# A change to a kernel

A Trainium2 kernel in raw Bass. Each change is traced through the code before it is run; then its result is given, and at the end why.

## The inputs

From the reference program:

~~~python
D_MODEL = 1024
BATCH = 1
SEQ = 512
DEPTH = 2
DEC_BATCH = 8
DEC_SEQ = 8
PAST_LEN = 4096
PAGE_SIZE = 128
N_MIXERS = 2
N_A_LAYERS = (DEPTH + 1) // 2
N_B_LAYERS = DEPTH // 2
HEAD_SIZE = 64
RWKV_HEADS = D_MODEL // HEAD_SIZE
DECAY_LORA = 64
AAA_LORA = 64
GATE_LORA = 128
GN_EPS = 6.4e-4
CONV_WIDTH = 31
LN_EPS = 1e-5
N_KEYS = 128
N_EXPERTS = N_KEYS * N_KEYS
PEER_HEADS = 8
PEER_TOPK = 16
PEER_DQ = 256
PEER_DK_HALF = PEER_DQ // 2
PEER_BLOCK = 128
RMS_EPS = 1e-6
kernel_name = "rwkv7_conformerconv_peer_hybrid_step"
_drawn_inputs = setup_inputs
def setup_inputs(seed: int = 0) -> dict:
    key = jax.random.key(seed)
    ks = iter(jax.random.split(key, 64))
    f32 = jnp.float32
    nrm = lambda shape, scale: jax.random.normal(next(ks), shape, f32) * scale
    D, A, Bn = D_MODEL, N_A_LAYERS, N_B_LAYERS
    H, N = RWKV_HEADS, HEAD_SIZE
    return {
        "x_prompt": nrm((BATCH, SEQ, D), 1.0),
        "x_sample": nrm((DEC_BATCH, DEC_SEQ, D), 1.0),
        "state_wkv": nrm((A, DEC_BATCH, H, N, N), 0.5),
        "state_shift": nrm((A, DEC_BATCH, D), 1.0),
        "state_conv": nrm((Bn, DEC_BATCH, CONV_WIDTH - 1, D), 0.5),
        "rwkv_mu": jax.random.uniform(next(ks), (A, 6, D), f32),
        "rwkv_w_rkv": nrm((A, 3, D, D), D ** -0.5),
        "rwkv_w0": nrm((A, D), 0.5) - 1.0,
        "rwkv_w1": nrm((A, D, DECAY_LORA), D ** -0.5),
        "rwkv_w2": nrm((A, DECAY_LORA, D), 0.5 * DECAY_LORA ** -0.5),
        "rwkv_a0": nrm((A, D), 0.1),
        "rwkv_a1": nrm((A, D, AAA_LORA), D ** -0.5),
        "rwkv_a2": nrm((A, AAA_LORA, D), 0.5 * AAA_LORA ** -0.5),
        "rwkv_g1": nrm((A, D, GATE_LORA), D ** -0.5),
        "rwkv_g2": nrm((A, GATE_LORA, D), GATE_LORA ** -0.5),
        "rwkv_k_k": 0.85 + nrm((A, D), 0.05),
        "rwkv_k_a": 1.0 + nrm((A, D), 0.05),
        "rwkv_r_k": nrm((A, H, N), 0.1),
        "rwkv_ln_w": 1.0 + nrm((A, D), 0.05),
        "rwkv_ln_b": nrm((A, D), 0.01),
        "rwkv_w_o": nrm((A, D, D), D ** -0.5),
        "conv_w_pw1": nrm((Bn, D, 2 * D), D ** -0.5),
        "conv_b_pw1": nrm((Bn, 2 * D), 0.01),
        "conv_w_dw": nrm((Bn, CONV_WIDTH, D), CONV_WIDTH ** -0.5),
        "conv_b_dw": nrm((Bn, D), 0.01),
        "conv_ln_g": 1.0 + nrm((Bn, D), 0.05),
        "conv_ln_b": nrm((Bn, D), 0.01),
        "conv_w_pw2": nrm((Bn, D, D), D ** -0.5),
        "conv_b_pw2": nrm((Bn, D), 0.01),
        "norm_mix": 1.0 + nrm((DEPTH, D), 0.05),
        "norm_ffn": 1.0 + nrm((DEPTH, D), 0.05),
        "peer_w_q": nrm((DEPTH, D, PEER_HEADS * PEER_DQ), D ** -0.5),
        "peer_sub_keys": nrm((DEPTH, PEER_HEADS, 2, N_KEYS, PEER_DK_HALF), PEER_DK_HALF ** -0.5),
        "peer_u": nrm((DEPTH, N_EXPERTS, D), D ** -0.5),
        "peer_v": nrm((DEPTH, N_EXPERTS, D), PEER_HEADS ** -0.5),
        "norm_final": 1.0 + nrm((D,), 0.05),
    }
def setup_inputs(seed=0):
    import zlib
    import numpy as np
    out = dict(_drawn_inputs(seed))
    spreads = {}
    factors = {'rwkv_ln_b': 2.774,
     'conv_b_pw1': 4.516,
     'conv_b_dw': 3.308,
     'conv_ln_b': 4.989,
     'conv_b_pw2': 3.636}
    for name, (base, spread) in spreads.items():
        noise = np.random.default_rng([zlib.crc32(name.encode()), seed]).standard_normal(out[name].shape)
        drawn = base * np.exp(spread * noise) if base else spread * noise
        out[name] = __import__('jax').numpy.asarray(drawn.astype(out[name].dtype))
    for name, factor in factors.items():
        out[name] = (out[name] * factor).astype(out[name].dtype)
    return out
~~~

## The kernel

This version passes the check below. Parts that the changes do not touch are left out, as marked.

~~~python
import concourse.bass as bass
from concourse import mybir
from contextlib import ExitStack
import numpy as np
F32 = mybir.dt.float32
U32 = mybir.dt.uint32
ALU = mybir.AluOpType
ACT = mybir.ActivationFunctionType
AX = mybir.AxisListType
P = 128
D = 1024
C = D // P
T = 512
SB, ST = 8, 8
NS = SB * ST
N = T + NS
HALF = N // 2
NB = T // P
HD = 64
# ... lines 20 to 24 left out
LEVELS = 7
SLEVELS = 3
LOWEST = -3.0e38
(MU0, W0, A0, K_K, K_A, R_K, LN_W, LN_B, B_PA, B_PG, B_DW, CLN_G, CLN_B, B_P2,
 NMIX0, NMIX1, NFFN0, NFFN1, NFIN, TAP0) = (0, 6, 7, 8, 9, 10, 11, 12, 13, 14, 15, 16, 17, 18,
# ... lines 30 to 44 stand in the diff
        return self.sem
class Region:
    def __init__(self, tensor, at=0):
        self.tensor, self.at = tensor, at
    def cut(self, *shape, parts=P, dtype=F32):
        n = int(np.prod(shape))
        view = self.tensor[0:parts, self.at:self.at + n]
        self.at += n
        assert self.at <= self.tensor.shape[1], (self.at, self.tensor.shape)
        if dtype != F32:
            view = view.bitcast(dtype)
        if len(shape) == 2:
            view = view.rearrange("p (a b) -> p a b", b=shape[1])
        if len(shape) == 3:
            view = view.rearrange("p (a b c) -> p a b c", b=shape[1], c=shape[2])
        return view
def halves(view):
    return view.rearrange("p (a b) -> p a b", b=HALF)
def of_banks(psum, bank, parts=slice(0, P)):
    return psum[parts, bank:bank + 2, 0:HALF]
def unsq(view, axis, n):
    return view.unsqueeze(axis).to_broadcast(list(view.shape[:axis]) + [n] + list(view.shape[axis:]))
def rmsnorm(nc, K, gain, out, store=None):
    n = K.name()
    act_s = Steps(K.sem(f"{n}_act"), [f"square{c}" for c in range(C)] + ["root"])
    pe_s = Steps(K.sem(f"{n}_pe"), [f"summed{c}" for c in range(C)])
    dve_s = Steps(K.sem(f"{n}_dve"), [f"scaled{c}" for c in range(C)])
    stored = K.sem(f"{n}_stored")
    sq = [K.small[:, 0:N], K.small[:, N:2 * N]]
    root, inv = K.small[:, 2 * N:3 * N], K.small[:, 3 * N:4 * N]
    with nc.Block() as block:
        @block.scalar
        def _(act):
            for c in range(C):
                if c >= 2:
                    act.wait_ge(pe_s.sem, pe_s.value(f"summed{c - 2}"))
                act.activation(sq[c % 2], K.x[:, c, :], ACT.Square).then_inc(act_s.at(f"square{c}"), 1)
            act.wait_ge(pe_s.sem, pe_s.value(f"summed{C - 1}"))
            act.activation(halves(root), of_banks(K.ps, 0), ACT.Sqrt,
                                      bias=K.eps[:, 0:1], scale=1.0 / D).then_inc(act_s.at("root"), 1)
# ... lines 85 to 102 left out
        def _(sp):
            if store is not None:
                for c in range(C):
                    sp.wait_ge(dve_s.sem, dve_s.value(f"scaled{c}"))
                    sp.dma_start(store[:, c, :], out[:, c, :]).then_inc(stored, 16)
                sp.wait_ge(stored, 16 * C)
def linear_into_x(nc, K, weights, src, bias=None):
    n = K.name()
    loaded = [K.sem(f"{n}_w{j}") for j in range(2)]
    pe_s = Steps(K.sem(f"{n}_pe"), ["product0", "product1"])
    dve_s = Steps(K.sem(f"{n}_dve"), ["added0", "added1"], start=1)
    with nc.Block() as block:
        @block.sync
        def _(sp):
            for j in range(2):
                sp.dma_start(K.w[j], weights[j]).then_inc(loaded[j], 16)
            with sp.Fori(1, C // 2) as i:
                for j in range(2):
                    sp.wait_ge(pe_s.sem, i * 2 + (j - 1))
                    sp.dma_start(K.w[j], weights[bass.ds(i * 2 + j, 1)].squeeze(0)).then_inc(loaded[j], 16)
        @block.tensor
        def _(pe):
            with pe.Fori(0, C // 2) as i:
                for j in range(2):
                    pe.wait_ge(dve_s.sem, dve_s.all_before(i))
# ... lines 128 to 135 left out
        def _(dve):
            dve_s.begin(dve)
            with dve.Fori(0, C // 2) as i:
                for j in range(2):
                    dve.wait_ge(pe_s.sem, pe_s.value(f"product{j}", i))
                    dst = K.x[:, bass.ds(i * 2 + j, 1), :].squeeze(1).rearrange("p (a b) -> p a b", b=HALF)
                    add = K.bias_cols[:, j:j + 1] if bias is not None else 0.0
# ... lines 143 to 147 left out
def load_constants(nc, K, I):
    loaded = K.sem("constants_loaded")
    with nc.Block() as block:
        @block.sync
        def _(sp):
            pairs = [(K.x, I["x"]), (K.par, I["par"]), (K.cst, I["cst"]), (K.level, I["level"])]
            for dst, src in pairs:
                sp.dma_start(dst, src).then_inc(loaded, 16)
# ... lines 156 to 160 left out
def time_mix_inputs(nc, K, I, h, xx, xm, hid_wa, hid_g):
    n = "mix"
    low, shift = K.low, K.shift
    loaded = K.sem(f"{n}_loaded")
    stored, rows_ready = K.sem(f"{n}_stored"), K.sem(f"{n}_rows_ready")
    new_shift = K.new_shift
    mixes = [f"mixed{m}_{k}" for m in (3, 4, 5) for k in range(C)]
    dve_s = Steps(K.sem(f"{n}_dve"), mixes)
    pe_s = Steps(K.sem(f"{n}_pe"), [f"used{m}_{k}" for m in (3, 4, 5) for k in range(C)])
    tmp = [K.small[:, 0:N], K.small[:, N:2 * N]]
    with nc.Block() as block:
        @block.sync
        def _(sp):
            sp.dma_start(low, I["low1"]).then_inc(loaded, 16)
            sp.dma_start(shift, I["shift"]).then_inc(loaded, 16)
            sp.wait_ge(rows_ready, 1)
            sp.dma_start(I["o_shift"], new_shift).then_inc(stored, 16)
            sp.wait_ge(stored, 16)
        @block.vector
        def _(dve):
# ... lines 181 to 189 left out
            for m in (3, 4, 5):
                for k in range(C):
                    if q >= 2:
                        dve.wait_ge(pe_s.sem, q - 1)
                    dve.scalar_tensor_tensor(out=tmp[q % 2], in0=xx[:, k, :],
                                                        scalar=K.par[:, MU0 + m, k:k + 1], in1=h[:, k, :],
                                                        op0=ALU.mult, op1=ALU.add).then_inc(dve_s.at(f"mixed{m}_{k}"), 1)
# ... lines 197 to 216 left out
        def _(act):
# ... lines 218 to 224 left out
            act.activation(halves(hid_wa[64:P, :]), of_banks(K.ps, 2, slice(64, P)), ACT.Copy)
            act.wait_ge(pe_s.sem, pe_s.value(f"used5_{C - 1}"))
            act.activation(halves(hid_g), of_banks(K.ps, 4), ACT.Sigmoid)
def wkv(nc, K, I, xm, y_out, hid_wa, hid_g, R):
    f = lambda: R.cut(N)
    dead_at = R.at
    r_s, k_s, sg, sq, kk, cum, lprev, kf = f(), f(), f(), f(), f(), f(), f(), f()
    av_at = R.at
    av, v_s, g_s, nrm = f(), f(), f(), f()
    e_pos, e_neg = f(), f()
    prev_at = R.at
    e_prev, at, bt, kt, rt, bon = f(), f(), f(), f(), f(), f()
# ... lines 237 to 243 stand in the diff
    l_at = R.at
    L, LT, X, XT = (R.cut(2, NB, P) for _ in range(4))
    g_at = R.at
    G, RB, RK = (R.cut(2, NB, P) for _ in range(3))
    Q0 = Region(K.arena, dead_at)
    co, coT, y1, y2 = ([Q0.cut(NB, P) for _ in range(2)] for _ in range(4))
    assert Q0.at <= av_at
    state = R.cut(P)
# ... lines 252 to 255 left out
    Q = Region(K.arena, R.at)
    s_state = Q.cut(SB, P)
# ... lines 258 to 260 left out
    sy1, sy2 = Q2.cut(2, NS, parts=NS), Q2.cut(2, NS, parts=NS)
    rT, rT2 = Q2.cut(NS), Q2.cut(NS)
    sr_tok, su_tok = Q2.cut(P, parts=NS), Q2.cut(P, parts=NS)
    Q3 = Region(K.arena, g_at)
    u_exp, v_exp = Q3.cut(SB, P, parts=NS), Q3.cut(SB, P, parts=NS)
# ... lines 266 to 289 stand in the diff
                  + ["level0"]
                  + [f"{x}{l}_{e}" for l in range(1, LEVELS) for x in ("XT", "X")[::both(l)] for e in range(2)]
# ... lines 292 to 328 stand in the diff
            def project(src, w, bank, name):
                for h in range(2):
                    for k in range(C):
                        last = pe.matmul(ps[:, bank + h, 0:HALF], w[:, k, :], src[:, k, h * HALF:(h + 1) * HALF],
                                         start=k == 0, stop=k == C - 1)
                last.then_inc(pe_s.at(name), 1)
            def expand(w, src, bank, name):
                for h in range(2):
# ... lines 337 to 378 stand in the diff
                        last.then_inc(pe_s.at(f"gram_{name}{e}"), 1)
                pe.wait_ge(dve_s.sem, dve_s.value("level0", i))
                for l in range(1, LEVELS):
                    for e in range(2):
# ... lines 383 to 412 left out
                for b in range(NB):
                    t = slice(b * P, (b + 1) * P)
                    if b:
                        pe.wait_ge(dve_s.sem, dve_s.value(f"state{b - 1}", i))
# ... lines 417 to 436 left out
                pe.wait_ge(dve_s.sem, dve_s.value(f"state{NB - 1}", i))
# ... lines 438 to 448 left out
                for l in range(1, SLEVELS):
# ... lines 450 to 456 left out
                    last.then_inc(pe_s.at(f"s_y{l}"), 1)
                    pe.wait_ge(act_s.sem, act_s.value(f"s_y{l}", i))
# ... lines 459 to 465 left out
                pe.wait_ge(state_loaded, i * 32 + 32)
# ... lines 467 to 475 left out
                last.then_inc(pe_s.at("s_RT"), 1)
                pe.wait_ge(dve_s.sem, dve_s.value("s_RT", i))
                pe.nop(nofuse=True)
                pe.transpose(ps[0:NS, 0, 0:P], rT, K.ident).then_inc(pe_s.at("s_R"), 1)
                pe.wait_ge(act_s.sem, act_s.value("s_R", i))
                pe.nop(nofuse=True)
                for e in range(2):
                    q = slice(64 * e, 64 * e + 64)
                    last = pe.matmul(ps[0:NS, 1, q], sXT[:, e, :], sr_tok[:, q], start=True, stop=True)
                last.then_inc(pe_s.at("s_U"), 1)
                pe.wait_ge(act_s.sem, act_s.value("s_U", i))
                pe.nop(nofuse=True)
                for e in range(2):
                    q = slice(64 * e, 64 * e + 64)
# ... lines 490 to 535 stand in the diff
                        act.activation(dst[:, e], ps[:, bank, :].rearrange("p (b f) -> p b f", f=P), ACT.Copy).then_inc(act_s.at(f"gram_{name}{e}"), 1)
                for l in range(1, LEVELS):
                    for j, (name, dst) in enumerate((("y1", y1), ("y2", y2))[::both(l)]):
                        for e in range(2):
                            act.wait_ge(pe_s.sem, pe_s.value(f"{name}{l}_{e}", i))
                            if l > 1:
                                act.wait_ge(pe_s.sem, pe_s.value(f"{('dXT', 'dX')[j]}{l - 1}_{e}", i))
                            act.activation(dst[e], ps[:, 4 * e + j, :].rearrange("p (b f) -> p b f", f=P),
                                                      ACT.Copy).then_inc(act_s.at(f"{name}{l}_{e}"), 1)
                for b in range(NB):
                    act.wait_ge(pe_s.sem, pe_s.value(f"R{b}", i))
                    act.activation(r_tok, ps[:, 0, 0:P], ACT.Copy).then_inc(act_s.at(f"R{b}"), 1)
                    act.wait_ge(pe_s.sem, pe_s.value(f"U{b}", i))
                    act.activation(u_tok, ps[:, 1, 0:P], ACT.Copy).then_inc(act_s.at(f"U{b}"), 1)
                act.wait_ge(pe_s.sem, pe_s.value(f"Y{NB - 1}", i))
                act.activation(y_s[:, 0:T], ps[:, 3, :], ACT.Copy).then_inc(act_s.at("Y"), 1)
                act.wait_ge(dve_s.sem, dve_s.value(f"state{NB - 1}", i))
                act.wait_ge(pe_s.sem, pe_s.value("s_tok", i))
                act.activation(stok, ps[0:NS, 4, 0:3 * P].rearrange("p (j f) -> p j f", f=P), ACT.Copy).then_inc(act_s.at("s_tok"), 1)
                for l in range(1, SLEVELS):
                    act.wait_ge(pe_s.sem, pe_s.value(f"s_y{l}", i))
                    if l > 1:
                        act.wait_ge(pe_s.sem, pe_s.value(f"s_d{l - 1}", i))
                    act.activation(sy1, ps[0:NS, 0, 0:2 * NS].rearrange("p (e f) -> p e f", f=NS), ACT.Copy)
                    act.activation(sy2, ps[0:NS, 0, 2 * NS:4 * NS].rearrange("p (e f) -> p e f", f=NS),
                                              ACT.Copy).then_inc(act_s.at(f"s_y{l}"), 1)
                act.wait_ge(pe_s.sem, pe_s.value("s_R", i))
                act.activation(sr_tok, ps[0:NS, 0, 0:P], ACT.Copy).then_inc(act_s.at("s_R"), 1)
                act.wait_ge(pe_s.sem, pe_s.value("s_U", i))
                act.activation(su_tok, ps[0:NS, 1, 0:P], ACT.Copy).then_inc(act_s.at("s_U"), 1)
# ... lines 566 to 583 stand in the diff
                blocks = cum[:, 0:T].rearrange("p (b t) -> p b t", t=P)
                seqs = cum[:, T:N].rearrange("p (b t) -> p b t", t=ST)
                dve.tensor_copy(sc[:, 0:NB], blocks[:, :, P // 2 - 1])
                dve.tensor_copy(sc[:, NB:2 * NB], blocks[:, :, P - 1])
                dve.tensor_copy(sc[:, 3 * NB:3 * NB + SB], seqs[:, :, ST - 1])
                dve.drain()
                tt(sc[:, 2 * NB:3 * NB], sc[:, NB:2 * NB], sc[:, 0:NB], ALU.subtract)
                tt(blocks, blocks, unsq(sc[:, 0:NB], 2, P), ALU.subtract)
                dve.drain()
                tt(lprev, cum, sg, ALU.subtract).then_inc(dve_s.at("logs"), 1)
                dve.wait_ge(act_s.sem, act_s.value("a", i))
                ts(kf, av, 1.0, prm[:, K_A:K_A + 1], ALU.subtract, ALU.mult)
                dve.drain()
                stt(out=kf, in0=kf, scalar=1.0, in1=k_s, op0=ALU.add, op1=ALU.mult)
                dve.wait_ge(act_s.sem, act_s.value("norm", i))
                ts(nrm, nrm, 1e-12, None, ALU.max)
                dve.drain()
                dve.reciprocal(nrm, nrm)
                dve.drain()
                stt(out=kk, in0=k_s, scalar=prm[:, K_K:K_K + 1], in1=nrm, op0=ALU.mult, op1=ALU.mult)
                stt(out=rk, in0=r_s, scalar=prm[:, R_K:R_K + 1], in1=kf, op0=ALU.mult, op1=ALU.mult).then_inc(dve_s.at("rk"), 1)
                dve.drain()
                dve.wait_ge(act_s.sem, act_s.value("exps", i))
                stt(out=at, in0=kk, scalar=-1.0, in1=e_prev, op0=ALU.mult, op1=ALU.mult)
                tt(ba, kk, av, ALU.mult)
                tt(kt, kf, e_neg, ALU.mult)
                tt(rt, r_s, e_pos, ALU.mult)
# ... lines 611 to 616 stand in the diff
                for e in range(2):
                    for name, dst, mask in (("G", G, K.m_before), ("RB", RB, K.m_upto), ("RK", RK, K.m_upto)):
                        dve.wait_ge(pe_s.sem, pe_s.value(f"gram_{name}{e}", i))
                        tt(dst[:, e], ps[:, banks[e, name], :].rearrange("p (b f) -> p b f", f=P),
                                      unsq(mask, 1, NB), ALU.mult).then_inc(dve_s.at(f"gram{name}{e}"), 1)
                dve.wait_ge(act_s.sem, act_s.value("gram_LT1", i))
                for src, dst, m in ((L, X, lev(0, 0)), (LT, XT, lev(0, 1))):
                    for e in range(2):
                        tt(dst[:, e], src[:, e], unsq(m, 1, NB), ALU.mult)
                dve.drain()
                for dst in (X, XT):
# ... lines 628 to 633 stand in the diff
                            dve.wait_ge(pe_s.sem, pe_s.value(f"{('dX', 'dXT')[both(l) - 1]}{l}_{e}", i))
                            tt(dst[:, e], dst[:, e],
                                          ps[:, 4 * e + 2 + j, :].rearrange("p (b f) -> p b f", f=P), ALU.add).then_inc(dve_s.at(f"{name}{l}_{e}"), 1)
                for b in range(NB):
                    dve.wait_ge(pe_s.sem, pe_s.value(f"S{b}", i))
                    stt(out=s_tmp, in0=ps[:, 2, 0:P], scalar=esc[:, 2 * NB + b:2 * NB + b + 1], in1=K.headones,
                        op0=ALU.mult, op1=ALU.mult)
                    dve.drain()
                    last = stt(out=state, in0=state, scalar=esc[:, NB + b:NB + b + 1], in1=s_tmp,
                               op0=ALU.mult, op1=ALU.add)
# ... lines 644 to 646 left out
                    last.then_inc(dve_s.at(f"state{b}"), 1)
# ... lines 648 to 657 left out
                for dst in (sX, sXT):
                    tt(dst, dst, unsq(K.ident[0:NS, 0:NS], 1, 2), ALU.add)
                for l in range(1, SLEVELS):
                    if l > 1:
                        dve.wait_ge(pe_s.sem, pe_s.value(f"s_d{l - 1}", i))
                        tt(sXT, sXT, ps[0:NS, 1, 0:2 * NS].rearrange("p (e f) -> p e f", f=NS), ALU.add)
                        tt(sX, sX, ps[0:NS, 1, 2 * NS:4 * NS].rearrange("p (e f) -> p e f", f=NS), ALU.add)
                    tt(sco, sL, unsq(lev(l, 0)[0:NS, 0:NS], 1, 2), ALU.mult)
                    tt(scoT, sLT, unsq(lev(l, 1)[0:NS, 0:NS], 1, 2), ALU.mult).then_inc(dve_s.at("s_gram" if l == 1 else f"s_X{l - 1}"), 1)
                dve.wait_ge(pe_s.sem, pe_s.value(f"s_d{SLEVELS - 1}", i))
                tt(sXT, sXT, ps[0:NS, 1, 0:2 * NS].rearrange("p (e f) -> p e f", f=NS), ALU.add).then_inc(dve_s.at(f"s_X{SLEVELS - 1}"), 1)
                dve.wait_ge(pe_s.sem, pe_s.value("s_RT", i))
# ... lines 670 to 682 stand in the diff
                    tt(s_prod[:, hb, :], ps[:, 6 + h, :].rearrange("p (b f) -> p b f", f=P), unsq(K.headones, 1, 4), ALU.mult)
                dve.drain()
# ... lines 685 to 699 stand in the diff
                tt(y_out[:, bass.ds(i, 1), :].squeeze(1), yc, g_s, ALU.mult).then_inc(dve_s.at("y"), 1)
        @block.gpsimd
        def _(pool):
            with pool.Fori(0, C) as i:
                pool.wait_ge(act_s.sem, act_s.value("gram_LT1", i))
                for l in range(1, LEVELS):
                    for e in range(2):
                        for name, dst, src, t in (("co", co, L, 0), ("coT", coT, LT, 1))[::both(l)]:
                            if l > 1:
                                pool.wait_ge(pe_s.sem, pe_s.value(f"{('y1', 'y2')[t]}{l - 1}_{e}", i))
                            pool.tensor_tensor(dst[e], src[:, e], unsq(lev(l, t), 1, NB), ALU.mult).then_inc(pool_s.at(f"{name}{l}_{e}"), 1)
def token_major(nc, K, src, dst):
    n = K.name()
    pe_s = Steps(K.sem(f"{n}_pe"), [f"turned{b}" for b in range(NB + 1)])
    act_s = Steps(K.sem(f"{n}_act"), [f"copied{b}" for b in range(NB + 1)])
    with nc.Block() as block:
# ... lines 716 to 726 left out
        def _(act):
            for b in range(NB + 1):
                m = P if b < NB else NS
                act.wait_ge(pe_s.sem, pe_s.value(f"turned{b}"))
                act.activation(dst[0:m, b, :].rearrange("p (a b) -> p a b", a=2),
                                          K.ps[0:m, 2 * (b % 2):2 * (b % 2) + 2, :], ACT.Copy).then_inc(act_s.at(f"copied{b}"), 1)
def add_token_major(nc, K, acc):
    n = K.name()
    pe_s = Steps(K.sem(f"{n}_pe"), [f"turned{b}" for b in range(NB + 1)])
    dve_s = Steps(K.sem(f"{n}_dve"), [f"added{b}" for b in range(NB + 1)])
# ... lines 737 to 757 left out
def peer(nc, K, I, layer, h, h_tok, acc, R):
# ... lines 759 to 777 left out
    wl = [K.sem(f"{n}_w{j}") for j in range(2)]
# ... lines 779 to 786 left out
        return (Steps(sem, before), Steps(sem, body, start=len(before)),
                Steps(sem, after, start=len(before) + (HEADS - 1) * len(body)))
# ... lines 789 to 798 left out
    ps = K.ps
    with nc.Block() as block:
# ... lines 801 to 883 left out
        def _(act):
# ... lines 885 to 899 left out
            def diagonals(V, a, b):
                m = rows[b]
                act.wait_ge(V.sem, V.value(f"coef{b}", a))
                for j in range(TOPK):
                    act.activation(diag[0:m, j, 0:m], K.ident[0:m, 0:m], ACT.Copy,
                                   scale=coef[0:m, j:j + 1]).then_inc(diag_ready, 1)
# ... lines 906 to 932 left out
        def _(dve):
            tt, ts, stt = dve.tensor_tensor, dve.tensor_scalar, dve.scalar_tensor_tensor
# ... lines 935 to 986 left out
            def add(S, Q, a, b):
# ... lines 988 to 1017 left out
def conv(nc, K, I, h, cv, R):
    PE_TAPS = 16
    up, us = R.cut(PAST + T), R.cut(SB, PAST + ST)
    sg, prm, diags = R.cut(N), R.cut(NPAR), R.cut(PE_TAPS, P)
    wl = [K.sem(f"conv_w{j}") for j in range(2)]
    small, stored, zeroed = K.sem("conv_small"), K.sem("conv_stored"), K.sem("conv_zeroed")
    pe_s = Steps(K.sem("conv_pe"), ["a", "g", "taps"], start=1)
    act_s = Steps(K.sem("conv_act"), ["gate", "diags"], start=1)
    dve_s = Steps(K.sem("conv_dve"), ["u", "sum"], start=1)
    ps = K.ps
    with nc.Block() as block:
# ... lines 1029 to 1075 left out
        def _(dve):
            dve_s.begin(dve)
            stt = dve.scalar_tensor_tensor
# ... lines 1079 to 1103 left out
def layernorm_silu(nc, K, v, w):
    act_s = Steps(K.sem("ln_act"), [f"square{c}" for c in range(C)] + ["root"])
    pe_s = Steps(K.sem("ln_pe"), ["sum"] + [f"summed{c}" for c in range(C)])
    dve_s = Steps(K.sem("ln_dve"), [f"centred{c}" for c in range(C)] + [f"scaled{c}" for c in range(C)])
    sq = [K.small[:, 0:N], K.small[:, N:2 * N]]
    mean, root = K.small[:, 2 * N:3 * N], K.small[:, 3 * N:4 * N]
    with nc.Block() as block:
# ... lines 1111 to 1136 left out
        def _(act):
# ... lines 1138 to 1144 left out
            for c in range(C):
                act.wait_ge(dve_s.sem, dve_s.value(f"scaled{c}"))
                act.activation(v[:, c, :], v[:, c, :], ACT.Silu, bias=K.par[:, CLN_B, c:c + 1],
                               scale=K.par[:, CLN_G, c:c + 1])
class Kernel:
    def __init__(self, nc, ctx):
        self.nc, self.ctx, self.phases = nc, ctx, 0
        sb = lambda name, shape: ctx.enter_context(nc.sbuf_tensor(name, shape, F32))[tuple(slice(None) for _ in shape)]
        self.x = sb("x", [P, C, N])
        self.par = sb("par", [P, NPAR, C])
        self.cst = sb("cst", [P, CST_COLS])
        self.level = sb("level", [P, 2 * LEVELS, P])
        self.wbuf = sb("wbuf", [P, 3 * (C + 1), P])
        self.eps = sb("eps", [P, 3])
        self.bias_cols = sb("bias_cols", [P, 2])
        self.arena = sb("arena", [P, ARENA])
        self.ps = ctx.enter_context(nc.psum_tensor("psum", [P, 8, 512], F32))[:, :, :]
        cut = Region(self.cst)
        self.ident, self.ones, self.headones = cut.cut(P), cut.cut(P), cut.cut(P)
        self.m_before, self.m_upto = cut.cut(P), cut.cut(P)
        self.ms_before, self.ms_upto = cut.cut(NS, parts=NS), cut.cut(NS, parts=NS)
        self.seq_of, self.iota, self.reset = cut.cut(SB, parts=NS), cut.cut(TOPK), cut.cut(N)
        self.w9 = [self.wbuf[:, j * (C + 1):(j + 1) * (C + 1), :] for j in range(3)]
        self.w = [w[:, 0:C, :] for w in self.w9]
    def sem(self, name):
        return self.ctx.enter_context(self.nc.semaphore(name))
# ... lines 1171 to 1175 left out
def build(nc, I):
    with ExitStack() as ctx:
        K = Kernel(nc, ctx)
# ... lines 1179 to 1181 left out
        K.small = K.arena[:, ARENA - 4 * N:ARENA]
        load_constants(nc, K, I)
        rmsnorm(nc, K, NMIX0, h)
        R = Region(K.arena, work)
        xm = [R.cut(C, N) for _ in range(3)]
        hid_wa, hid_g = R.cut(N), R.cut(N)
        X = Region(K.arena, R.at)
        xx = X.cut(C, N)
        K.low, K.shift, K.new_shift = X.cut(C, 2 * P), X.cut(C, SB), X.cut(C, 1 + SB)
# ... lines 1191 to 1193 left out
        for layer, gain in ((0, NFFN0), (1, NFFN1)):
            if layer == 1:
                rmsnorm(nc, K, NMIX1, h)
                R = Region(K.arena, work)
# ... lines 1198 to 1202 left out
            R = Region(K.arena, work)
# ... lines 1204 to 1207 left out
        rmsnorm(nc, K, NFIN, h, store=I["o_y"])
# ... lines 1209 to 1225 left out
def kernel(**inputs):
# ... lines 1227 to 1243 left out
    low2 = np.concatenate([a["rwkv_w2"][0], a["rwkv_a2"][0], a["rwkv_g2"][0]], axis=0)
# ... lines 1245 to 1269 left out
    I = {k: nc.dram_tensor(f"in_{k}", v.shape, F32, kind="ExternalInput").ap() for k, v in arrays.items()}
    I |= {k: nc.dram_tensor(f"out_{k}", s, F32, kind="ExternalOutput").ap() for k, s in outs.items()}
# ... lines 1272 to 1284 left out
~~~

## The check

Each version is built for the chip and then run in the instruction-level simulator with its race detector on. The run must end, and the outputs must be finite and agree with the reference within bounds. A version can fail by a data race, a semaphore race, a deadlock, NaN or inf, wrong values, a read of memory that it has not written, or a refusal by the build. The simulator fills memory that was never written with NaN and refuses most reads of bytes that still belong to an earlier tile. The race detector takes semaphore waits and drains, with what follows from them, as order. Queue order serves between TensorE's matmuls and transposes, except in the row-tile case below; on another engine it does not order a compute instruction's write after an earlier compute instruction's read, whatever the distance. It also counts as data races, when nothing orders them, two engines on one PSUM bank and 32-partition quadrant, reads included; two matmuls from different row tiles of one tiling mode into one bank and quadrant; and two Pool instructions in which different Q7 cores both read or both write the same 16 partitions, the cores being counted from each operand's start partition. A wait on an engine's compute instruction covers its earlier compute instructions. Most reads of SBUF or PSUM bytes last written under another tensor's name are refused, padding included.

## Change 1, to the kernel above

~~~diff
--- before.py
+++ after.py
@@ -30,15 +30,19 @@
                                             19, 20, 21, 22, 23, 24)
 NPAR = TAP0 + TAPS
 class Steps:
-    def __init__(self, sem, names, start=0):
-        self.sem, self.names, self.start, self.next = sem, list(names), start, 0
+    def __init__(self, sem, names, start=0, a_pass_ahead=False):
+        self.sem, self.names, self.next = sem, list(names), 0
+        self.start = len(self.names) if a_pass_ahead else start
     def value(self, name, i=0):
         return i * len(self.names) + (self.start + self.names.index(name) + 1)
     def all_before(self, i):
         return i * len(self.names) + self.start
+    def before(self, name, i):
+        assert self.start == len(self.names)
+        return i * len(self.names) + (self.names.index(name) + 1)
     def begin(self, engine):
-        assert self.start == 1 and self.next == 0
-        engine.sem_inc(self.sem, 1)
+        assert self.start and self.next == 0
+        engine.sem_inc(self.sem, self.start)
     def at(self, name):
         assert self.names[self.next] == name, (name, self.names[self.next])
         self.next = (self.next + 1) % len(self.names)
@@ -237,7 +241,7 @@
     ba, rk = lprev, sq
     y_s, yc, ysq, sd = e_pos, e_neg, e_prev, nrm
     low2 = R.cut(2, P)
-    prm = R.cut(NPAR)
+    prm, ln = R.cut(NPAR), R.cut(2)
     sc = R.cut(3 * NB + SB)
     esc = R.cut(3 * NB + SB)
     ptok = R.cut(3, NB, P)
@@ -266,24 +270,24 @@
     s_prod = Q3.cut(SB, P)
     both = lambda l: 1 if l < LEVELS - 1 else 2
     wl = [K.sem(f"wkv_w{j}") for j in range(3)]
-    small_loaded, state_loaded = K.sem("wkv_small_loaded"), K.sem("wkv_state_loaded")
+    low_loaded, prm_loaded, state_loaded = (K.sem(f"wkv_{x}_loaded") for x in ("low", "prm", "state"))
     stored, zeroed = K.sem("wkv_stored"), K.sem("wkv_zeroed")
     pe_s = Steps(K.sem("wkv_pe"),
-                 ["k", "w", "a", "r", "v", "g", "norm", "bonus", "tok_b", "tok_k", "tok_v"]
+                 ["w", "k", "a", "r", "norm", "v", "g", "bonus", "tok_v", "tok_b", "tok_k"]
                  + [f"gram_{x}{e}" for e in range(2) for x in ("L", "LT", "G", "RB", "RK")]
                  + [f"{x}{l}_{e}" for l in range(1, LEVELS) for x in ("y1", "y2", "dXT", "dX")[::both(l)] for e in range(2)]
                  + [f"{x}{b}" for b in range(NB) for x in ("R", "U", "Y", "S")]
                  + ["s_tok", "s_gram0", "s_gram1"]
                  + [f"s_{x}{l}" for l in range(1, SLEVELS) for x in ("y", "d")]
-                 + ["s_RT", "s_R", "s_U", "s_Y", "s_S", "mean", "var"], start=1)
+                 + ["s_RT", "s_R", "s_U", "s_Y", "mean", "s_S", "var"], a_pass_ahead=True)
     act_s = Steps(K.sem("wkv_act"),
-                  ["k", "ksq", "w", "a", "r", "v", "g", "norm", "exps", "tok_b", "tok_k", "tok_v"]
+                  ["w", "k", "ksq", "a", "r", "norm", "exps", "v", "g", "tok_v", "tok_b", "tok_k"]
                   + [f"gram_{x}{e}" for e in range(2) for x in ("L", "LT")]
                   + [f"{x}{l}_{e}" for l in range(1, LEVELS) for x in ("y1", "y2")[::both(l)] for e in range(2)]
                   + [f"{x}{b}" for b in range(NB) for x in ("R", "U")]
                   + ["Y", "s_tok"]
                   + [f"s_y{l}" for l in range(1, SLEVELS)]
-                  + ["s_R", "s_U", "ysq", "sd"], start=1)
+                  + ["s_R", "s_U", "ysq", "sd"], a_pass_ahead=True)
     dve_s = Steps(K.sem("wkv_dve"),
                   ["logs", "rk", "factors", "bonus"]
                   + [f"gram{x}{e}" for e in range(2) for x in ("G", "RB", "RK")]
@@ -292,37 +296,50 @@
                   + [f"state{b}" for b in range(NB)]
                   + ["s_gram"]
                   + [f"s_X{l}" for l in range(1, SLEVELS)]
-                  + ["s_RT", "s_exp", "s_y", "s_state", "yc", "y"], start=1)
+                  + ["s_RT", "s_y", "s_exp", "yc", "s_state", "y"], a_pass_ahead=True)
     pool_s = Steps(K.sem("wkv_pool"), [f"{x}{l}_{e}" for l in range(1, LEVELS) for e in range(2) for x in ("co", "coT")[::both(l)]])
     ps = K.ps
     lev = lambda l, t: K.level[:, 2 * l + t, :]
     with nc.Block() as block:
         @block.sync
         def _(sp):
-            sp.sem_inc(stored, 16)
-            sp.wait_ge(zeroed, 1)
-            with sp.Fori(0, C) as i:
-                sp.wait_ge(pe_s.sem, pe_s.all_before(i))
-                sp.wait_ge(act_s.sem, act_s.all_before(i))
-                sp.wait_ge(dve_s.sem, dve_s.all_before(i))
-                sp.wait_ge(stored, i * 64 + 16)
-                for j, m in enumerate((1, 0, 2)):
-                    sp.dma_start(K.w[j], I["w_rkv"][bass.ds(i * 3 + m, 1)].squeeze(0)).then_inc(wl[j], 16)
-                    if j == 0:
-                        sp.dma_start(low2, I["low2"][bass.ds(i, 1)].squeeze(0)).then_inc(small_loaded, 16)
-                        sp.dma_start(prm, I["cpar"][bass.ds(i, 1)].squeeze(0)).then_inc(small_loaded, 16)
+            sp.sem_inc(stored, 64)
+            weight = (1, 0, 2)
+            def load_state(i):
                 for e in range(2):
                     q = slice(64 * e, 64 * e + 64)
                     sp.dma_start(s_state[q, :, q], I["state"][bass.ds(i, 1), q].squeeze(0)).then_inc(state_loaded, 16)
-                sp.wait_ge(dve_s.sem, dve_s.value(f"state{NB - 1}", i))
+            sp.dma_start(low2, I["low2"][0]).then_inc(low_loaded, 16)
+            sp.dma_start(prm, I["cpar"][0]).then_inc(prm_loaded, 16)
+            for j, m in enumerate(weight):
+                sp.dma_start(K.w[j], I["w_rkv"][m]).then_inc(wl[j], 16)
+            sp.wait_ge(zeroed, 1)
+            load_state(0)
+            with sp.Fori(1, C) as i:
+                for j, (name, m) in enumerate(zip(("k", "r", "v"), weight)):
+                    sp.wait_ge(pe_s.sem, pe_s.before(name, i))
+                    sp.dma_start(K.w[j], I["w_rkv"][bass.ds(i * 3 + m, 1)].squeeze(0)).then_inc(wl[j], 16)
+                sp.wait_ge(pe_s.sem, pe_s.before("g", i))
+                sp.dma_start(low2, I["low2"][bass.ds(i, 1)].squeeze(0)).then_inc(low_loaded, 16)
+                sp.wait_ge(act_s.sem, act_s.before("a", i))
+                sp.wait_ge(dve_s.sem, dve_s.before("rk", i))
+                sp.dma_start(prm, I["cpar"][bass.ds(i, 1)].squeeze(0)).then_inc(prm_loaded, 16)
+                sp.wait_ge(dve_s.sem, dve_s.before(f"state{NB - 1}", i))
                 for e in range(2):
                     q = slice(64 * e, 64 * e + 64)
-                    sp.dma_start(I["o_wkv_p"][bass.ds(i, 1), q].squeeze(0), state[q, q]).then_inc(stored, 16)
-                sp.wait_ge(dve_s.sem, dve_s.value("s_state", i))
+                    sp.dma_start(I["o_wkv_p"][bass.ds(i - 1, 1), q].squeeze(0), state[q, q]).then_inc(stored, 16)
+                sp.wait_ge(dve_s.sem, dve_s.before("s_state", i))
                 for e in range(2):
                     q = slice(64 * e, 64 * e + 64)
-                    sp.dma_start(I["o_wkv_s"][bass.ds(i, 1), q].squeeze(0), s_state[q, :, q]).then_inc(stored, 16)
-            sp.wait_ge(stored, C * 64 + 16)
+                    sp.dma_start(I["o_wkv_s"][bass.ds(i - 1, 1), q].squeeze(0), s_state[q, :, q]).then_inc(stored, 16)
+                sp.wait_ge(stored, i * 64 + 64)
+                load_state(i)
+            sp.wait_ge(dve_s.sem, dve_s.value("s_state", C - 1))
+            for e in range(2):
+                q = slice(64 * e, 64 * e + 64)
+                sp.dma_start(I["o_wkv_p"][C - 1, q], state[q, q]).then_inc(stored, 16)
+                sp.dma_start(I["o_wkv_s"][C - 1, q], s_state[q, :, q]).then_inc(stored, 16)
+            sp.wait_ge(stored, C * 64 + 64)
         @block.tensor
         def _(pe):
             pe_s.begin(pe)
@@ -337,42 +354,41 @@
                     last = pe.matmul(ps[:, bank + h, 0:HALF], w, src[:, h * HALF:(h + 1) * HALF], start=True, stop=True)
                 last.then_inc(pe_s.at(name), 1)
             with pe.Fori(0, C) as i:
-                pe.wait_ge(act_s.sem, act_s.all_before(i))
-                pe.wait_ge(dve_s.sem, dve_s.all_before(i))
+                pe.wait_ge(low_loaded, i * 16 + 16)
+                expand(low2[0:64, 0, :], hid_wa[0:64, :], 4, "w")
                 pe.wait_ge(wl[0], i * 16 + 16)
-                project(xm[1], K.w[0], 0, "k")
-                pe.wait_ge(small_loaded, i * 32 + 32)
-                expand(low2[0:64, 0, :], hid_wa[0:64, :], 2, "w")
-                expand(low2[64:P, 0, :], hid_wa[64:P, :], 4, "a")
+                project(xm[1], K.w[0], 2, "k")
+                pe.wait_ge(dve_s.sem, dve_s.before("s_state", i))
+                expand(low2[64:P, 0, :], hid_wa[64:P, :], 6, "a")
+                pe.wait_ge(act_s.sem, act_s.before("sd", i))
                 pe.wait_ge(wl[1], i * 16 + 16)
-                project(xm[0], K.w[1], 6, "r")
-                pe.wait_ge(act_s.sem, act_s.value("ksq", i))
+                project(xm[0], K.w[1], 0, "r")
+                pe.wait_ge(act_s.sem, act_s.value("a", i))
+                expand(K.headones, sq, 6, "norm")
                 pe.wait_ge(wl[2], i * 16 + 16)
-                project(xm[2], K.w[2], 0, "v")
+                project(xm[2], K.w[2], 2, "v")
                 pe.wait_ge(act_s.sem, act_s.value("w", i))
-                expand(low2[:, 1, :], hid_g, 2, "g")
-                pe.wait_ge(act_s.sem, act_s.value("a", i))
-                expand(K.headones, sq, 4, "norm")
+                expand(low2[:, 1, :], hid_g, 4, "g")
+                pe.wait_ge(act_s.sem, act_s.value("norm", i))
                 pe.wait_ge(dve_s.sem, dve_s.value("rk", i))
-                pe.wait_ge(act_s.sem, act_s.value("r", i))
                 expand(K.headones, rk, 6, "bonus")
-                pe.wait_ge(act_s.sem, act_s.value("v", i))
-                pe.wait_ge(act_s.sem, act_s.value("g", i))
-                pe.wait_ge(act_s.sem, act_s.value("norm", i))
-                pe.wait_ge(dve_s.sem, dve_s.value("bonus", i))
-                for j, (src, name) in enumerate(((bt, "tok_b"), (kt, "tok_k"), (v_s, "tok_v"))):
+                for src, bank, name, other, ready in ((v_s, 2, "tok_v", act_s, "v"), (bt, 0, "tok_b", dve_s, "factors"),
+                                                      (kt, 1, "tok_k", act_s, "r")):
+                    pe.wait_ge(other.sem, other.value(ready, i))
                     for b in range(NB):
-                        last = pe.transpose(ps[:, j, b * P:(b + 1) * P], src[:, b * P:(b + 1) * P], K.ident)
+                        last = pe.transpose(ps[:, bank, b * P:(b + 1) * P], src[:, b * P:(b + 1) * P], K.ident)
                     last.then_inc(pe_s.at(name), 1)
                 bank = {(0, "L"): 4, (0, "LT"): 5, (0, "G"): 6, (0, "RB"): 7, (0, "RK"): 0,
                         (1, "L"): 1, (1, "LT"): 2, (1, "G"): 3, (1, "RB"): 4, (1, "RK"): 5}
                 for e in range(2):
                     q = slice(64 * e, 64 * e + 64)
-                    for name, left, right, free in (("L", at, bt, (None, "tok_k")), ("LT", bt, at, (None, "tok_v")),
+                    for name, left, right, free in (("L", at, bt, ("g", "tok_k")), ("LT", bt, at, (None, "tok_v")),
                                                     ("G", kt, at, (None, None)), ("RB", bt, rt, (None, "gram_L0")),
                                                     ("RK", kt, rt, ("tok_b", "gram_LT0"))):
                         if free[e]:
                             pe.wait_ge(act_s.sem, act_s.value(free[e], i))
+                        if (e, name) == (0, "G"):
+                            pe.wait_ge(dve_s.sem, dve_s.value("bonus", i))
                         for b in range(NB):
                             t = slice(b * P, (b + 1) * P)
                             last = pe.matmul(ps[:, bank[e, name], t], left[q, t], right[q, t], start=True, stop=True)
@@ -490,46 +506,45 @@
                     pe.matmul(ps[q, 3, NS:2 * NS], su_tok[:, q], sRB[:, e, :], start=True, stop=False)
                     last = pe.matmul(ps[q, 3, NS:2 * NS], stok[:, 2, q], sRK[:, e, :], start=False, stop=True)
                 last.then_inc(pe_s.at("s_Y"), 1)
+                pe.wait_ge(dve_s.sem, dve_s.value("s_y", i))
+                expand(K.headones, y_s, 0, "mean")
                 pe.wait_ge(dve_s.sem, dve_s.value("s_exp", i))
                 for h in range(2):
                     hb = slice(4 * h, 4 * h + 4)
                     pe.matmul(ps[:, 6 + h, :], stok[:, 0, :], u_exp[:, hb, :], start=True, stop=False)
                     last = pe.matmul(ps[:, 6 + h, :], stok[:, 1, :], v_exp[:, hb, :], start=False, stop=True)
                 last.then_inc(pe_s.at("s_S"), 1)
-                pe.wait_ge(dve_s.sem, dve_s.value("s_y", i))
-                expand(K.headones, y_s, 0, "mean")
                 pe.wait_ge(act_s.sem, act_s.value("ysq", i))
-                expand(K.headones, ysq, 4, "var")
+                expand(K.headones, ysq, 0, "var")
         @block.scalar
         def _(act):
             act_s.begin(act)
             with act.Fori(0, C) as i:
-                act.wait_ge(dve_s.sem, dve_s.all_before(i))
-                act.wait_ge(pe_s.sem, pe_s.all_before(i))
-                act.wait_ge(small_loaded, i * 32 + 32)
+                act.wait_ge(prm_loaded, i * 16 + 16)
+                act.wait_ge(pe_s.sem, pe_s.value("w", i))
+                act.activation(halves(sg), of_banks(ps, 4), ACT.Sigmoid, bias=prm[:, W0:W0 + 1]).then_inc(act_s.at("w"), 1)
                 act.wait_ge(pe_s.sem, pe_s.value("k", i))
-                act.activation(halves(k_s), of_banks(ps, 0), ACT.Copy).then_inc(act_s.at("k"), 1)
-                act.activation(halves(sq), of_banks(ps, 0), ACT.Square, scale=prm[:, K_K:K_K + 1]).then_inc(act_s.at("ksq"), 1)
-                act.wait_ge(pe_s.sem, pe_s.value("w", i))
-                act.activation(halves(sg), of_banks(ps, 2), ACT.Sigmoid, bias=prm[:, W0:W0 + 1]).then_inc(act_s.at("w"), 1)
+                act.activation(halves(k_s), of_banks(ps, 2), ACT.Copy).then_inc(act_s.at("k"), 1)
+                act.activation(halves(sq), of_banks(ps, 2), ACT.Square, scale=prm[:, K_K:K_K + 1]).then_inc(act_s.at("ksq"), 1)
                 act.wait_ge(pe_s.sem, pe_s.value("a", i))
-                act.activation(halves(av), of_banks(ps, 4), ACT.Sigmoid, bias=prm[:, A0:A0 + 1]).then_inc(act_s.at("a"), 1)
+                act.activation(halves(av), of_banks(ps, 6), ACT.Sigmoid, bias=prm[:, A0:A0 + 1]).then_inc(act_s.at("a"), 1)
                 act.wait_ge(pe_s.sem, pe_s.value("r", i))
-                act.activation(halves(r_s), of_banks(ps, 6), ACT.Copy).then_inc(act_s.at("r"), 1)
-                act.wait_ge(pe_s.sem, pe_s.value("v", i))
-                act.activation(halves(v_s), of_banks(ps, 0), ACT.Copy).then_inc(act_s.at("v"), 1)
-                act.wait_ge(pe_s.sem, pe_s.value("g", i))
-                act.activation(halves(g_s), of_banks(ps, 2), ACT.Copy).then_inc(act_s.at("g"), 1)
+                act.activation(halves(r_s), of_banks(ps, 0), ACT.Copy).then_inc(act_s.at("r"), 1)
+                act.wait_ge(dve_s.sem, dve_s.before("y", i))
                 act.wait_ge(pe_s.sem, pe_s.value("norm", i))
-                act.activation(halves(nrm), of_banks(ps, 4), ACT.Sqrt).then_inc(act_s.at("norm"), 1)
+                act.activation(halves(nrm), of_banks(ps, 6), ACT.Sqrt).then_inc(act_s.at("norm"), 1)
                 act.wait_ge(dve_s.sem, dve_s.value("logs", i))
                 act.activation(e_pos, cum, ACT.Exp, scale=-KAPPA)
                 act.activation(e_neg, cum, ACT.Exp, scale=KAPPA)
                 act.activation(e_prev, lprev, ACT.Exp, scale=-KAPPA)
                 act.activation(esc, sc, ACT.Exp, scale=-KAPPA).then_inc(act_s.at("exps"), 1)
-                for j, name in enumerate(("tok_b", "tok_k", "tok_v")):
+                act.wait_ge(pe_s.sem, pe_s.value("v", i))
+                act.activation(halves(v_s), of_banks(ps, 2), ACT.Copy).then_inc(act_s.at("v"), 1)
+                act.wait_ge(pe_s.sem, pe_s.value("g", i))
+                act.activation(halves(g_s), of_banks(ps, 4), ACT.Copy).then_inc(act_s.at("g"), 1)
+                for j, bank, name in ((2, 2, "tok_v"), (0, 0, "tok_b"), (1, 1, "tok_k")):
                     act.wait_ge(pe_s.sem, pe_s.value(name, i))
-                    act.activation(ptok[:, j], ps[:, j, :].rearrange("p (b f) -> p b f", f=P), ACT.Copy).then_inc(act_s.at(name), 1)
+                    act.activation(ptok[:, j], ps[:, bank, :].rearrange("p (b f) -> p b f", f=P), ACT.Copy).then_inc(act_s.at(name), 1)
                 for e, (bL, bLT) in enumerate(((4, 5), (1, 2))):
                     for name, dst, bank in (("L", L, bL), ("LT", LT, bLT)):
                         act.wait_ge(pe_s.sem, pe_s.value(f"gram_{name}{e}", i))
@@ -566,18 +581,15 @@
                 act.wait_ge(dve_s.sem, dve_s.value("yc", i))
                 act.activation(ysq, yc, ACT.Square).then_inc(act_s.at("ysq"), 1)
                 act.wait_ge(pe_s.sem, pe_s.value("var", i))
-                act.activation(halves(sd), of_banks(ps, 4), ACT.Sqrt, bias=K.eps[:, 1:2], scale=1.0 / HD).then_inc(act_s.at("sd"), 1)
+                act.activation(halves(sd), of_banks(ps, 0), ACT.Sqrt, bias=K.eps[:, 1:2], scale=1.0 / HD).then_inc(act_s.at("sd"), 1)
         @block.vector
         def _(dve):
             dve_s.begin(dve)
             tt, ts, stt = dve.tensor_tensor, dve.tensor_scalar, dve.scalar_tensor_tensor
             dve.memset(s_state, 0.0).then_inc(zeroed, 1)
             with dve.Fori(0, C) as i:
-                dve.wait_ge(act_s.sem, act_s.all_before(i))
-                dve.wait_ge(pe_s.sem, pe_s.all_before(i))
-                dve.wait_ge(small_loaded, i * 32 + 32)
-                dve.wait_ge(stored, i * 64 + 16)
-                dve.memset(state, 0.0)
+                dve.wait_ge(prm_loaded, i * 16 + 16)
+                dve.tensor_copy(ln, prm[:, LN_W:LN_W + 2])
                 dve.wait_ge(act_s.sem, act_s.value("w", i))
                 dve.tensor_tensor_scan(cum, K.reset, sg, 0.0, ALU.mult, ALU.add)
                 dve.drain()
@@ -611,6 +623,7 @@
                 dve.drain()
                 tt(bt, ba, e_neg, ALU.mult).then_inc(dve_s.at("factors"), 1)
                 dve.memset(sc_state[0], 0.0)
+                dve.wait_ge(act_s.sem, act_s.value("v", i))
                 dve.wait_ge(pe_s.sem, pe_s.value("bonus", i))
                 tt(halves(bon), of_banks(ps, 6), halves(v_s), ALU.mult).then_inc(dve_s.at("bonus"), 1)
                 banks = {(0, "G"): 6, (0, "RB"): 7, (0, "RK"): 0, (1, "G"): 3, (1, "RB"): 4, (1, "RK"): 5}
@@ -628,6 +641,8 @@
                     for e in range(2):
                         last = tt(dst[:, e], dst[:, e], unsq(K.ident, 1, NB), ALU.add)
                 last.then_inc(dve_s.at("level0"), 1)
+                dve.wait_ge(stored, i * 64 + 64)
+                dve.memset(state, 0.0)
                 for l in range(1, LEVELS):
                     for j, (name, dst) in enumerate((("XT", XT), ("X", X))[::both(l)]):
                         for e in range(2):
@@ -670,13 +685,15 @@
                 dve.tensor_copy(rT2, ps[:, 2, NS:2 * NS])
                 dve.drain()
                 tt(rT, ps[:, 2, 0:NS], rT2, ALU.add).then_inc(dve_s.at("s_RT"), 1)
-                dve.wait_ge(act_s.sem, act_s.value("s_U", i))
                 tt(v_exp, unsq(stok[:, 2, :], 1, SB), unsq(K.seq_of, 2, P), ALU.mult)
-                tt(u_exp, unsq(su_tok, 1, SB), unsq(K.seq_of, 2, P), ALU.mult).then_inc(dve_s.at("s_exp"), 1)
                 dve.wait_ge(pe_s.sem, pe_s.value("s_Y", i))
                 dve.tensor_copy(y_s[:, T:N], ps[:, 3, 0:NS])
                 dve.drain()
                 tt(y_s[:, T:N], y_s[:, T:N], ps[:, 3, NS:2 * NS], ALU.add).then_inc(dve_s.at("s_y"), 1)
+                tt(u_exp, unsq(su_tok, 1, SB), unsq(K.seq_of, 2, P), ALU.mult).then_inc(dve_s.at("s_exp"), 1)
+                dve.wait_ge(pe_s.sem, pe_s.value("mean", i))
+                stt(out=halves(yc), in0=of_banks(ps, 0), scalar=-1.0 / HD, in1=halves(y_s),
+                               op0=ALU.mult, op1=ALU.add).then_inc(dve_s.at("yc"), 1)
                 dve.wait_ge(pe_s.sem, pe_s.value("s_S", i))
                 for h in range(2):
                     hb = slice(4 * h, 4 * h + 4)
@@ -685,15 +702,12 @@
                 tt(s_state, s_state, s_prod, ALU.add)
                 dve.drain()
                 tt(s_state, s_state, unsq(esc[:, 3 * NB:3 * NB + SB], 2, P), ALU.mult).then_inc(dve_s.at("s_state"), 1)
-                dve.wait_ge(pe_s.sem, pe_s.value("mean", i))
-                stt(out=halves(yc), in0=of_banks(ps, 0), scalar=-1.0 / HD, in1=halves(y_s),
-                               op0=ALU.mult, op1=ALU.add).then_inc(dve_s.at("yc"), 1)
                 dve.wait_ge(act_s.sem, act_s.value("sd", i))
                 dve.reciprocal(sd, sd)
                 dve.drain()
                 tt(yc, yc, sd, ALU.mult)
                 dve.drain()
-                ts(yc, yc, prm[:, LN_W:LN_W + 1], prm[:, LN_B:LN_B + 1], ALU.mult, ALU.add)
+                ts(yc, yc, ln[:, 0:1], ln[:, 1:2], ALU.mult, ALU.add)
                 dve.drain()
                 tt(yc, yc, bon, ALU.add)
                 dve.drain()
~~~

### Trace

**Step 1. Hunks in order.**
- `Steps`: `a_pass_ahead` sets `start` to the pass length. `before(name, i)` is added, and `begin` increments by `start`.
- `ln = R.cut(2)`: two new arena columns.
- Semaphores: `small_loaded` splits into `low_loaded` and `prm_loaded`. The pe, act and dve name lists are reordered.
- sync: first-pass loads move ahead of the loop. The loop runs 1..7, loads pass i and stores pass i-1.
- tensor: new banks are w 4/5, k 2/3, a 6/7, r 0/1, norm 6/7, v 2/3, g 4/5, bonus 6/7, tok_v 2, tok_b 0, tok_k 1. `mean` moves before `s_S`, and `var` goes to 0/1.
- scalar: same order and banks, with `before("y")` ahead of `nrm`.
- vector: entry waits are gone, a copy into `ln` is added, and the `state` memset, `v_exp`, `u_exp` and `yc` move.

**Step 2. Semaphore arithmetic.** The pe list has 11+10+44+16+3+4+7 = 95 names. `value(name, i-1)` is (i-1)*95+95+idx+1, which equals `before(name, i)` = i*95+idx+1. At i=0 `before` is at most 95, and `begin` supplies that. A first real increment makes 96 = `value("w", 0)`. The numbers agree for passes 0, 1 and 7.

**Step 3. Do the lists match issue order?** The `at` assert would refuse a mismatch.
- pe: w,k,a,r,norm,v,g,bonus,tok_v,tok_b,tok_k, with tail s_Y,mean,s_S,var. Equal.
- act: w,k,ksq,a,r,norm,exps,v,g,tok_v,tok_b,tok_k. Equal.
- dve tail: s_RT,s_y,s_exp,yc,s_state,y. Equal.

**Step 4. Weight and parameter loads.** Can `K.w[0]` be overwritten while read? SP at i=1 waits for pe "k" of pass 0, and PE had itself waited for `wl[0]` >= 16, so only one DMA per semaphore is in flight. The same holds for r and v. `low2` is read by w, a and g, of which g is last, and SP waits for "g". `prm` is read on ScalarE by w, ksq and a, and on VectorE from the `ln` copy through `rk`. SP waits for act "a" and dve "rk", both of which follow their engine's `prm_loaded` wait. The late reader of LN_W and LN_B now uses `ln`. That hazard is gone.

**Step 5. `stored`.** SP starts at 64. At i=1 four stores add 64, giving 128 = `i * 64 + 64`. After i=7 the value is 512, and the last four stores make 576 = `C * 64 + 64`. Can VectorE's wait at pass i see other increments? The next stores need `state3` of pass i, which VectorE signals after its wait. Every wait is for the whole total, so partial DMA counts cannot meet it early.

**Step 6. `state` and `s_state`.** The memset now follows `level0` and the `stored` wait, so the stores of i-1 have finished reading. PE's first read of `sc_state` is in left-out lines. It must follow the level products, and the X/XT increments from level 1 on come after the memset in VectorE order; the exact wait is not printed. VectorE's own read in the block loop follows a drain. `load_state(i)` comes after `s_state` of i-1 and after its stores. The reader waits for `state_loaded` i*32+32, which is the full sum of two DMAs.

**Step 7. PSUM at the pass boundary.**
- w into 4/5: the tail no longer uses 4/5, since `var` is on 0/1. ScalarE's `s_tok` read of bank 4 precedes later PE waits on act.
- k into 2/3: VectorE reads bank 2 for s_RT and bank 3 for s_y, and PE waited for `s_y` before `mean`.
- a into 6/7: PE waits for `before("s_state")`, which follows VectorE's read of 6/7.
- r into 0/1: PE waits for `before("sd")`, the last reader. The `mean` read precedes yc, then ysq, then var.

**Step 8. PSUM inside the front.**
- norm waits for act "a", freeing 6/7.
- v needs k's two ScalarE reads done, and act "a" follows both.
- g waits for act "w".
- bonus waits for act "norm".
- tok_v on bank 2 waits for act "v".
- tok_b on bank 0 waits for `factors`, which follows `exps` and so act "r"; tok_k on bank 1 waits for "r" too.
- L0 on 4 waits for act "g", which also frees 5 for LT0. G0 on 6 waits for `bonus`, and RB0 on 7 is covered.
- RK0 waits for tok_b, L1 for tok_k, and LT1 for tok_v. G1 on bank 3 has v's read behind it.

**Step 9. SBUF across passes.** ScalarE's early writes are `sg`, `k_s`, `sq`, `av` and `r_s`. VectorE's tail uses `bon`, `g_s`, `yc`, `sd` and `ln`, which are disjoint from those. `nrm` (= sd), `e_pos`, `e_neg`, `e_prev`, `v_s` and `g_s` are written after `before("y")`. Q0 covers r_s through kf, and its PE readers finished before "w" of pass i, for which ScalarE waits. VectorE's write of `cum` waits for act "w", so it inherits the same order. The `ln` overwrite follows the previous `ts(yc, ...)` by two drains.

**Step 10. Operands of the front.** `rk` reads `r_s`, and VectorE had waited for act "norm", which is after "r". `bon` reads `v_s`, covered by the added wait for act "v". PE's norm reads `sq`, and "ksq" precedes "a". `tok_k` reads `kt`, written before `factors`.

**Step 11. Tail moves.** `u_exp` reads `su_tok` although its act wait is gone. VectorE waits for pe `s_Y`, and PE waited for act `s_U` before it, so the order follows. `v_exp` lies on RB, whose PE reads ended before `s_RT`. ScalarE now writes `ysq` = `e_prev` possibly beside `s_S`. `s_S` reads `stok`, `u_exp` and `v_exp`; the last two are at `g_at`, but `stok`'s place is left out. The printed lines show no overlap.

**Step 12. Cycle search.** PE s_S needs s_exp, which VectorE gives before waiting for mean. VectorE's s_state precedes its sd wait. PE var needs ysq, which needs yc. PE's "a" of pass i needs only i-1. ScalarE's norm waits for y of i-1, which needs sd of i-1, already issued. SP's waits at i concern pass i-1, for which all loads were issued earlier. No cycle appears.

**Step 13. Weighing.** No fault is found. The riskiest new access is r writing banks 0/1 after the moved `var`, closed by `pe.wait_ge(act_s.sem, act_s.before("sd", i))`. The residual doubts are the left-out places of `stok` and of PE's first wait before reading `sc_state`. The forecast is that this version should pass.

Verdict before the run: it passes the check (chance of passing: 85 in 100).

### Result

The version passed the check.

## Why change 1 passed

A near version failed with a data race:

~~~text
RaceCondition: Single-core race (core 0)
READ(arena) without proper synchronization with prior op WRITE(arena) which is Activation instruction #25, but this READ is only synchronized with Activation instructions through #24.
Prior Instruction I-1274 : ACT Activation wait:S[wkv_pe]>=R[Activation_tmp_1271] out=[dt.float32@arena_set+24768:[[41450, 128], [1, 576]]] in=[dt.float32@psum_set+1024:[[4096, 128], [512, 2], [1, 288]], 0, 1, 0] func=ActivationFunctionType.Copy  update:S[wkv_act]++1
[cut]
~~~

From that version to this one:

~~~diff
--- before.py
+++ after.py
@@ -624,4 +624,5 @@
                 tt(bt, ba, e_neg, ALU.mult).then_inc(dve_s.at("factors"), 1)
                 dve.memset(sc_state[0], 0.0)
+                dve.wait_ge(act_s.sem, act_s.value("v", i))
                 dve.wait_ge(pe_s.sem, pe_s.value("bonus", i))
                 tt(halves(bon), of_banks(ps, 6), halves(v_s), ALU.mult).then_inc(dve_s.at("bonus"), 1)
~~~

The easiest place to break is VectorE's read of `v_s` in `tt(halves(bon), of_banks(ps, 6), halves(v_s), ALU.mult)`.

Before the change, ScalarE ran `v` ahead of `norm` and `exps`. VectorE's wait for `act_s.value("exps", i)` therefore also covered the write of `v_s`.

The change puts `v` after `exps`. PE's `bonus` now needs only act `norm` and dve `rk`, and act `norm` precedes `v`. The waits for `exps` and pe `bonus` thus leave the copy unordered. The added `dve.wait_ge(act_s.sem, act_s.value("v", i))` orders it.

The near version lacks exactly that line. Its message names an ACT Copy into the arena from `psum_set+1024` with `[512, 2], [1, 288]`, which is banks 2 and 3. The copies to `k_s` and `v_s` both have that form, but act `k` lies before `exps`, so the write is the one of `v_s`. The reader is not named; likely it is the `bon` product, after the missing wait.

The deciding rule comes from the check's text: a wait on an engine's compute instruction covers its earlier compute instructions, not later ones. The Trainium skill's architecture page likewise has engines run in parallel, synchronised only by semaphores. The chip was not run.

The trace in hindsight. The forecast was right. Step 10 decided it: "covered by the added wait for act "v"". It does not say that the `exps` wait had covered this before, and step 13 ranks r on banks 0/1 as riskiest instead.

Step 1 is false in "`v_exp`, `u_exp` and `yc` move": the `v_exp` line stays in place and only the `s_U` wait before it goes. Its "entry waits are gone" is too wide: a `prm_loaded` wait stands at entry.

The 95 names, 96, 128, 512 and 576 recount correctly.

Steps 6 and 11 rested on left-out lines, and so did step 9, since the base of `Q2` is not printed. The pass settles the doubts about `sc_state` and `stok` for the simulator only.

To carry over. When one engine's steps are reordered, list every consumer that relied on a later step's wait to cover an earlier write, and check that the moved write still lies at or before a step the consumer waits for.
